# A change to a kernel

A Trainium2 kernel in Tile for eight cores. Each change is traced through the code before it is run; then its result is given, and at the end why.

## The inputs

From the reference program:

~~~python
D_MODEL = 1024
BATCH = 1
SEQ = 512
DEPTH = 1
DEC_BATCH = 1
DEC_SEQ = 256
PAST_LEN = 128
DA_HEADS = 4
DA_HEAD_DIM = 64
DA_V_DIM = 2 * DA_HEAD_DIM
DA_WIDTH = DA_HEADS * DA_V_DIM
Q_BLOCK = 128
T5_BUCKETS = 32
T5_MAX_DIST = 128
GRID_W = 64
NA_HEADS = 8
NA_HEAD_DIM = 64
NA_WIDTH = NA_HEADS * NA_HEAD_DIM
NA_ROWS_MAX = 8
NA_COLS = 16
SPLIT_SIZES = (
    DA_HEADS * 2 * DA_HEAD_DIM,
    DA_HEADS * 2 * DA_HEAD_DIM,
    DA_WIDTH,
    DA_WIDTH,
    NA_WIDTH,
    NA_WIDTH,
    NA_WIDTH,
    NA_WIDTH,
    2 * D_MODEL,
)
IN_WIDTH = 4 * DA_WIDTH + 4 * NA_WIDTH + 2 * D_MODEL
NORM_EPS = 1e-6
SUBLN_EPS = 1e-5
kernel_name = "gated_diffattn_natten_encoder"
_drawn_inputs = setup_float32
def setup_float32(seed: int = 0) -> dict:
    key = jax.random.key(0)
    ks = jax.random.split(key, 15)
    def nrm(k, shape, scale):
        return jax.random.normal(k, shape, jnp.float32) * scale
    return {
        "x_prompt": nrm(ks[0], (BATCH, SEQ, D_MODEL), 1.0),
        "x_sample": nrm(ks[1], (DEC_BATCH, DEC_SEQ, D_MODEL), 1.0),
        "t5_rel_bias": nrm(ks[2], (T5_BUCKETS, DA_HEADS), 0.5),
        "pre_norm_w": 1.0 + nrm(ks[3], (DEPTH, D_MODEL), 0.05),
        "post_norm_w": 1.0 + nrm(ks[4], (DEPTH, D_MODEL), 0.05),
        "w_in": nrm(ks[5], (DEPTH, D_MODEL, IN_WIDTH), D_MODEL ** -0.5),
        "lambda_q1": nrm(ks[6], (DEPTH, DA_HEAD_DIM), 0.1),
        "lambda_k1": nrm(ks[7], (DEPTH, DA_HEAD_DIM), 0.1),
        "lambda_q2": nrm(ks[8], (DEPTH, DA_HEAD_DIM), 0.1),
        "lambda_k2": nrm(ks[9], (DEPTH, DA_HEAD_DIM), 0.1),
        "subln_w": 1.0 + nrm(ks[10], (DEPTH, DA_V_DIM), 0.05),
        "na_rpb": nrm(ks[11], (DEPTH, NA_HEADS, 2 * NA_ROWS_MAX - 1, 2 * NA_COLS - 1), 0.5),
        "w_o_diff": nrm(ks[12], (DEPTH, DA_WIDTH, D_MODEL), DA_WIDTH ** -0.5),
        "w_o_na": nrm(ks[13], (DEPTH, NA_WIDTH, D_MODEL), NA_WIDTH ** -0.5),
        "w_out": nrm(ks[14], (DEPTH, D_MODEL, D_MODEL), D_MODEL ** -0.5),
    }
def setup_float32(seed=0):
    import zlib
    import numpy as np
    out = dict(_drawn_inputs(seed))
    spreads = {}
    factors = {'lambda_q1': 3.009, 'lambda_k2': 8.0}
    for name, (base, spread) in spreads.items():
        noise = np.random.default_rng([zlib.crc32(name.encode()), seed]).standard_normal(out[name].shape)
        drawn = base * np.exp(spread * noise) if base else spread * noise
        out[name] = jnp.asarray(drawn.astype(out[name].dtype))
    for name, factor in factors.items():
        out[name] = (out[name] * factor).astype(out[name].dtype)
    return out
def setup_inputs():
    return {k: jnp.asarray(v).astype(jnp.bfloat16) for k, v in setup_float32(0).items()}
~~~

## The kernel

This version passes the check below.

~~~python
import numpy as np
import ml_dtypes
import concourse.bass as bass
from concourse import mybir
F32 = mybir.dt.float32
BF16 = mybir.dt.bfloat16
ALU = mybir.AluOpType
ACTF = mybir.ActivationFunctionType
GROUPS = [list(range(8))]
NEG = -1.0e30
NORM_EPS = 1e-6
SUBLN_EPS = 1e-5
LAM_INIT = 0.2
def input_shard_spec():
    return {}
def _bucket_onehot():
    rel = np.arange(1024) - 511
    nb, max_exact = 16, 8
    ret = np.where(rel > 0, nb, 0)
    n = np.abs(rel)
    nf = np.maximum(n, 1).astype(np.float32)
    large = max_exact + (
        np.log(nf / np.float32(max_exact)) / np.float32(np.log(128 / max_exact)) * np.float32(nb - max_exact)
    ).astype(np.int32)
    large = np.minimum(large, nb - 1)
    bucket = ret + np.where(n < max_exact, n, large)
    return (bucket[None, :] == np.arange(32)[:, None]).astype(ml_dtypes.bfloat16)
def _col_mask():
    cq = ((127 - np.arange(128)) % 64)[:, None]
    ck = np.arange(64)[None, :]
    start = np.clip(cq - 8, 0, 48)
    return np.where((ck >= start) & (ck < start + 16), 0.0, NEG).astype(np.float32)
def _constants():
    eye = np.eye(128, dtype=np.float32)
    return np.concatenate([eye, eye[::-1], _col_mask()], axis=1).astype(ml_dtypes.bfloat16)
def _selectors():
    rows = []
    for c in range(8):
        da = 1.0 if c < 4 else 0.0
        na = 1.0 - da
        rows.append([da, na, da / 128.0, da * SUBLN_EPS + na, 0.5 * (1.0 - LAM_INIT) * da, 0.5 * na, -LAM_INIT * da + na, 0.0])
    return np.array(rows, np.float32)
def kernel(tc, ins, outs):
    nc = tc.nc
    V, S, P, T, Y = nc.vector, nc.scalar, nc.gpsimd, nc.tensor, nc.sync
    xs = [ins["x_prompt"], ins["x_sample"]]
    w_in = ins["w_in"]
    onehot_d = nc.inline_tensor(_bucket_onehot(), name="bucket_onehot")
    const_d = nc.inline_tensor(_constants(), name="const_table")
    sel_d = nc.inline_tensor(_selectors(), name="core_sel")
    flat_d = nc.dram_tensor("flat_bias", [16, 1024], BF16)
    ET = mybir.EngineType
    with (
        tc.sbuf_pool(name="const", bufs=1) as cp,
        tc.sbuf_pool(name="work", bufs=3) as wp,
        tc.psum_pool(name="ps", bufs=1) as pp,
        tc.manual_schedule(engines={ET.PE, ET.SP, ET.Activation, ET.DVE, ET.Pool}),
    ):
        nbuf = {"s": 3, "p": 2, "f": 2, "m": 1}
        def psum(tag, name, shape=(128, 512), dtype=F32):
            return pp.tile(list(shape), dtype, tag=tag, name=name, bufs=nbuf[tag])
        xt = [cp.tile([128, 1024], BF16, name=f"x{t}") for t in range(6)]
        wt = [cp.tile([128, 8, 128], BF16, name=f"wt{b}") for b in range(4)]
        wg = cp.tile([128, 8, 256], BF16, name="wg")
        def load_x(t):
            src = xs[0][0, t * 128:(t + 1) * 128, :] if t < 4 else xs[1][0, (t - 4) * 128:(t - 3) * 128, :]
            Y.dma_start(out=xt[t][:], in_=src)
        def load_w(b):
            Y.dma_start(out=wt[b][:], in_=w_in[0, :, bass.ds(base + b * 512, 128)].rearrange("(k p) c -> p k c", p=128))
        ctab = cp.tile([128, 320], BF16, name="ctab")
        S.dma_start(out=ctab[:], in_=const_d[:, :])
        ident, aident, mask = ctab[:, 0:128], ctab[:, 128:256], ctab[:, 256:320]
        wrow = cp.tile([9, 128], BF16, name="wrow")
        S.dma_start(out=wrow[0:8, :], in_=ins["pre_norm_w"][0, :].rearrange("(k p) -> k p", p=128))
        S.dma_start(out=wrow[8:9, :], in_=ins["subln_w"][0:1, :])
        t5 = cp.tile([32, 4], BF16, name="t5")
        S.dma_start(out=t5[:], in_=ins["t5_rel_bias"][:, :])
        onehot = cp.tile([32, 1024], BF16, name="onehot")
        S.dma_start(out=onehot[:], in_=onehot_d[:, :])
        for t in range(4):
            load_x(t)
        pid = Y.partition_id()
        base = (pid // 4) * 2048 + (pid % 4) * 128
        load_w(1)
        load_w(0)
        load_x(4)
        load_x(5)
        warm = cp.tile([128, 512], BF16, name="warm")
        V.memset(warm[:], 0.0)
        rp = cp.tile([8, 1024], BF16, name="rp")
        V.memset(rp[:], 0.0)
        onecol = cp.tile([128, 1], BF16, name="onecol")
        V.memset(onecol[:], 1.0)
        mhalf = cp.tile([128, 8], F32, name="mhalf")
        V.memset(mhalf[:], -0.5)
        gpid = P.partition_id()
        sel = cp.tile([128, 8], F32, name="sel")
        P.dma_start(out=sel[:], in_=sel_d[bass.ds(gpid, 1), :].to_broadcast([128, 8]))
        P.dma_start(
            out=rp[:, 48:48 + 960].rearrange("h (r c) -> h r c", c=64)[:, :, 0:31],
            in_=ins["na_rpb"][0, :, :, :],
        )
        QZ = [cp.tile([128, 768], BF16, name=f"QZ{m}") for m in range(2)]
        P.memset(QZ[0][64:128, :], 0.0)
        P.memset(QZ[1][0:64, :], 0.0)
        lam_in = cp.tile([128, 4, 64], BF16, name="lam_in")
        def load_lambda():
            for i, k in enumerate(["lambda_q1", "lambda_k1", "lambda_q2", "lambda_k2"]):
                P.dma_start(out=lam_in[:, i, :], in_=ins[k][0:1, :].to_broadcast([128, 64]))
        wps = psum("m", "warm_ps")
        def warmup(n):
            for i in range(n):
                T.matmul(wps[:], warm[:, 0:128], warm[:], start=True, stop=True)
        warmup(5)
        identf = cp.tile([128, 128], F32, name="identf")
        V.tensor_copy(identf[:], ident)
        t5d = cp.tile([32, 8], BF16, name="t5d")
        V.tensor_copy(t5d[:].rearrange("b (h m) -> b h m", m=2), t5[:].unsqueeze(2).to_broadcast([32, 4, 2]))
        wcol_ps = psum("f", "wcol_ps", (128, 1024), BF16)
        T.transpose(wcol_ps[:, 0:9], wrow[:, :], ident[0:9, 0:9])
        wcol = cp.tile([128, 9], F32, name="wcol")
        V.tensor_copy(wcol[:], wcol_ps[:, 0:9])
        flat = cp.tile([8, 1024], BF16, name="flat")
        fps = []
        for i in range(2):
            fp = psum("f", "fp")
            T.matmul(fp[0:8, :], t5d[:], onehot[:, i * 512:(i + 1) * 512], start=True, stop=True)
            fps.append(fp)
        S.activation(flat[:, 0:512], fps[0][0:8, :], ACTF.Copy)
        S.activation(flat[:, 512:1024], fps[1][0:8, :], ACTF.Copy)
        Y.dma_start(out=flat_d[0:8, :], in_=flat[:])
        Y.dma_start(out=flat_d[8:16, :], in_=rp[:])
        load_w(2)
        load_w(3)
        E = [cp.tile([128, 896], BF16, name=f"E{m}") for m in range(2)]
        for m in range(2):
            row = flat_d[bass.ds(pid * 2 + m, 1), :]
            Y.dma_start(out=E[m][:], in_=bass.AP(row.tensor, row.offset, [[1, 128], [1, 896]]))
        Y.dma_start(out=wg[:], in_=w_in[0, :, bass.ds(pid * 256 + 4096, 256)].rearrange("(k p) c -> p k c", p=128))
        isDA, isNA, msA, msB = sel[:, 0:1], sel[:, 1:2], sel[:, 2:3], sel[:, 3:4]
        hT = cp.tile([128, 8, 768], BF16, name="hT")
        ss = cp.tile([128, 6], F32, name="ss")
        rstd = cp.tile([128, 6], F32, name="rstd")
        junkA = cp.tile([128, 1024], BF16, name="junkA")
        junkV = cp.tile([128, 1024], BF16, name="junkV")
        Rb = cp.tile([128, 768], F32, name="Rb")
        tps = {}
        def xpose(t):
            g, i = t // 2, t % 2
            if i == 0:
                tps[g] = [psum("sp"[h], "tp", (128, 4, 256), BF16) for h in range(2)]
            for kt in range(8):
                T.transpose(tps[g][kt // 4][:, kt % 4, i * 128:(i + 1) * 128], xt[t][:, kt * 128:(kt + 1) * 128], ident)
        def xevac_v(g):
            V.tensor_tensor(
                hT[:, 0:4, g * 256:(g + 1) * 256], tps[g][0][:], wcol[:, 0:4].unsqueeze(2).to_broadcast([128, 4, 256]), ALU.mult
            )
        def xevac_s(g):
            for k in range(4):
                S.activation(hT[:, 4 + k, g * 256:(g + 1) * 256], tps[g][1][:, k, :], ACTF.Copy, scale=wcol[:, 4 + k:5 + k])
        def stat_s(t):
            S.activation(junkA[:], xt[t][:], ACTF.Square, accum_out=ss[:, t:t + 1])
        def stat_v(t):
            V.tensor_tensor_reduce(junkV[:], xt[t][:], xt[t][:], 1.0, 0.0, ALU.mult, ALU.add, ss[:, t:t + 1])
        def rpow(g):
            sl = slice(2 * g, 2 * g + 2)
            P.tensor_scalar(rstd[:, sl], ss[:, sl], 1.0 / 1024, NORM_EPS, ALU.mult, ALU.add)
            P.tensor_tensor(rstd[:, sl], rstd[:, sl], mhalf[:, 0:2], ALU.pow)
        def bcast_rstd(g):
            rb = psum("f", "rb", (128, 256))
            for i in range(2):
                T.transpose(rb[:, i * 128:(i + 1) * 128], rstd[:, 2 * g + i:2 * g + i + 1].to_broadcast([128, 128]), identf[:])
            V.tensor_copy(Rb[:, g * 256:(g + 1) * 256], rb[:])
        KT = cp.tile([128, 768], BF16, name="KT")
        Vm = [[cp.tile([128, 2, 128], BF16, name=f"V{m}_{p}") for p in range(3)] for m in range(2)]
        zs = cp.tile([128, 768], BF16, name="zs")
        sg = cp.tile([128, 8, 2, 96], BF16, name="sg")
        def proj(lhs, lo, n):
            ps = psum("f", "proj")
            for kt in range(8):
                T.matmul(ps[:, 0:n], lhs(kt), hT[:, kt, lo:lo + n], start=kt == 0, stop=kt == 7)
            return ps
        def qproj(lo, n):
            ps = proj(lambda kt: wt[0][:, kt, :], lo, n)
            for m in range(2):
                r = slice(64 * m, 64 * m + 64)
                V.scalar_tensor_tensor(
                    QZ[m][r, lo:lo + n].rearrange("p (t q) -> p t q", q=128)[:, :, ::-1],
                    ps[r, 0:n].rearrange("p (t q) -> p t q", q=128), 0.125,
                    Rb[r, lo:lo + n].rearrange("p (t q) -> p t q", q=128), ALU.mult, ALU.mult)
        def kproj(lo, n):
            ps = proj(lambda kt: wt[1][:, kt, :], lo, n)
            V.tensor_tensor(KT[:, lo:lo + n], ps[:, 0:n], Rb[:, lo:lo + n], ALU.mult)
        def vproj(p):
            ps = psum("f", "vps", (128, 2, 128))
            for i in range(2):
                t = 2 * p + i
                for kt in range(8):
                    T.matmul(ps[:, i, :], hT[:, kt, t * 128:(t + 1) * 128], wt[2][:, kt, :], start=kt == 0, stop=kt == 7)
            v0, v1 = Vm[0][p], Vm[1][p]
            V.tensor_tensor(v0[:], ps[:], rstd[:, 2 * p:2 * p + 2].unsqueeze(2).to_broadcast([128, 2, 128]), ALU.mult)
            P.tensor_scalar(v1[:, :, 0:64], v0[:, :, 0:64], isDA, None, ALU.mult)
            P.tensor_copy(v1[:, :, 64:128], v0[:, :, 64:128])
            P.tensor_scalar(v0[:, :, 64:128], v0[:, :, 64:128], isDA, None, ALU.mult)
        def zproj(lo, n):
            ps = proj(lambda kt: wt[3][:, kt, :], lo, n)
            zf = wp.tile([128, 512], F32, name="zf", bufs=2)
            zt = wp.tile([128, 512], F32, name="zt", bufs=2)
            V.tensor_tensor(zf[:, 0:n], ps[:, 0:n], Rb[:, lo:lo + n], ALU.mult)
            S.activation(zt[:, 0:n], zf[:, 0:n], ACTF.Tanh, scale=0.5)
            V.scalar_tensor_tensor(zs[:, lo:lo + n], zt[:, 0:n], 1.0, zf[:, 0:n], ALU.add, ALU.mult)
        def gproj(i, lo, n):
            ns = n // 64 if lo < 512 else 8
            ps = proj(lambda kt: wg[:, kt, i * 128:(i + 1) * 128], lo, n)
            gf = wp.tile([128, 512], F32, name="gf", bufs=2)
            V.tensor_tensor(gf[:, 0:n], ps[:, 0:n], Rb[:, lo:lo + n], ALU.mult)
            gt = wp.tile([128, 512], F32, name="gt", bufs=2)
            S.activation(gt[:, 0:n], gf[:, 0:n], ACTF.Tanh, scale=0.5)
            dst = sg[:, lo // 64:lo // 64 + ns, i, 0:64] if lo < 512 else sg[:, :, i, 64:96]
            P.tensor_scalar(dst, gt[:, 0:n].rearrange("p (s q) -> p s q", s=ns), 0.5, 0.5, ALU.mult, ALU.add)
        ozT = cp.tile([128, 8, 96], BF16, name="ozT")
        units = [(t, m) for t in range(6) for m in range(2)]
        state = {}
        PTs = {}
        def pe_s(u):
            t, m = units[u]
            k0, nk = (0, 512) if t < 4 else (512, 256)
            sp = psum("s", "sp")
            T.matmul(sp[:, 0:nk], QZ[m][:, t * 128:(t + 1) * 128], KT[:, k0:k0 + nk], start=True, stop=True)
            state[u] = sp
        def dve_max(u):
            t, m = units[u]
            nk = 512 if t < 4 else 256
            e0 = 384 - 128 * (t if t < 4 else t - 4)
            sp = state[u]
            nm = wp.tile([128, 1], F32, name="nm", bufs=4)
            V.tensor_tensor_reduce(sp[:, 0:nk], sp[:, 0:nk], E[m][:, e0:e0 + nk], -1.0, 3.0e38, ALU.add, ALU.min, nm[:])
            state[u] = (sp, nm)
        def act_exp(u):
            t, m = units[u]
            nk = 512 if t < 4 else 256
            sp, nm = state[u]
            pr = wp.tile([128, 512], BF16, name="pr", bufs=4)
            sm = wp.tile([128, 1], F32, name="sm", bufs=4)
            S.activation(pr[:, 0:nk], sp[:, 0:nk], ACTF.Exp, bias=nm[:], scale=-1.0, accum_out=sm[:])
            state[u] = (pr, sm)
        def dve_diag(u):
            t, m = units[u]
            pr, sm = state[u]
            rc = wp.tile([128, 1], F32, name="rc", bufs=4)
            V.reciprocal(rc[:], sm[:])
            dg = wp.tile([128, 128], BF16, name="dg", bufs=4)
            if m == 0:
                V.tensor_scalar(dg[:], aident, rc[:], None, ALU.mult)
            else:
                V.tensor_scalar(dg[:], aident, rc[:], s1[:], ALU.mult, ALU.mult)
            state[u] = (pr, dg)
        def pe_t(u):
            t, m = units[u]
            g, i = t // 2, t % 2
            pr, dg = state[u]
            if g not in PTs:
                PTs[g] = wp.tile([128, 2, 4, 256], BF16, name="PT", bufs=2)
            nkt = 4 if t < 4 else 2
            pt = psum("p", "pt", (128, 4, 128))
            for kt in range(nkt):
                T.matmul(pt[:, kt, :], pr[:, kt * 128:(kt + 1) * 128], dg[:], start=True, stop=True)
            state[u] = (pt, nkt, PTs[g][:, m, 0:nkt, i * 128:(i + 1) * 128])
        def ev_pt(u, eng):
            pt, nkt, dst = state.pop(u)
            if eng is S:
                S.activation(dst, pt[:, 0:nkt, :], ACTF.Copy)
            else:
                V.tensor_copy(dst, pt[:, 0:nkt, :])
        gstate = {}
        def pv(g):
            PT = PTs[g]
            nkt = 4 if g < 2 else 2
            kb = 0 if g < 2 else 4
            mt = psum("m", "op")
            op = mt[:, 0:256]
            for m in range(2):
                for kt in range(nkt):
                    T.matmul(op, Vm[m][(kb + kt) // 2][:, (kb + kt) % 2, :], PT[:, m, kt, :], start=m == 0 and kt == 0, stop=m == 1 and kt == nkt - 1)
            sq = wp.tile([128, 256], BF16, name="sq", bufs=2)
            S.activation(sq[:], op, ACTF.Square)
            u = wp.tile([128, 256], F32, name="u", bufs=2)
            V.scalar_tensor_tensor(u[:], op, wh[:], zs[:, g * 256:(g + 1) * 256], ALU.mult, ALU.mult)
            gstate[g] = (mt, sq, u)
        def post1(g):
            mt, sq, u = gstate[g]
            for i in range(2):
                T.matmul(mt[:, 256 + i:257 + i], sq[:, i * 128:(i + 1) * 128], onecol[:], start=True, stop=True)
            ms = wp.tile([128, 2], F32, name="ms", bufs=2)
            V.tensor_scalar(ms[:], mt[:, 256:258], msA, msB, ALU.mult, ALU.add)
            rs = wp.tile([128, 2], F32, name="rs", bufs=2)
            P.tensor_tensor(rs[:], ms[:], mhalf[:, 0:2], ALU.pow)
            gstate[g] = (mt, rs, u)
        def post2(g):
            mt, rs, u = gstate.pop(g)
            for i in range(2):
                T.transpose(mt[:, 256 + i * 128:384 + i * 128], rs[:, i:i + 1].to_broadcast([128, 128]), identf[:])
            if g < 2:
                dst, n = ozT[:, 4 * g:4 * g + 4, 0:64], 4
            else:
                dst, n = ozT[:, :, 64:96], 8
            V.tensor_tensor(dst, u[:].rearrange("p (s q) -> p s q", s=n), mt[:, 256:512].rearrange("p (s q) -> p s q", s=n), ALU.mult)
        stat_s(0)
        xpose(0)
        stat_v(1)
        xpose(1)
        rpow(0)
        xevac_v(0)
        xevac_s(0)
        stat_s(2)
        xpose(2)
        stat_v(3)
        xpose(3)
        rpow(1)
        bcast_rstd(0)
        xevac_v(1)
        xevac_s(1)
        bcast_rstd(1)
        load_lambda()
        lsum = cp.tile([128, 2], F32, name="lsum")
        ljunk = cp.tile([128, 64], F32, name="ljunk")
        lexp = cp.tile([128, 2], F32, name="lexp")
        nl = cp.tile([128, 1], F32, name="nl")
        s1 = cp.tile([128, 1], F32, name="s1")
        wh = cp.tile([128, 1], F32, name="wh")
        maskI = cp.tile([128, 64], BF16, name="maskI")
        V.tensor_scalar(wh[:], wcol[:, 8:9], sel[:, 4:5], sel[:, 5:6], ALU.mult, ALU.add)
        V.tensor_scalar(maskI[:], mask, isNA, None, ALU.mult)
        kproj(0, 512)
        qproj(0, 256)
        for m in range(2):
            Ev = E[m][:].rearrange("p (j c) -> p j c", c=64)
            V.tensor_tensor(Ev, Ev, maskI[:].unsqueeze(1).to_broadcast([128, 14, 64]), ALU.add)
        for u in range(3):
            pe_s(u)
        stat_s(4)
        dve_max(0)
        act_exp(0)
        qproj(256, 256)
        for i in range(2):
            V.tensor_tensor_reduce(
                ljunk[:], lam_in[:, 2 * i, :], lam_in[:, 2 * i + 1, :], 1.0, 0.0, ALU.mult, ALU.add, lsum[:, i:i + 1]
            )
        S.activation(lexp[:], lsum[:], ACTF.Exp)
        dve_max(1)
        act_exp(1)
        xpose(4)
        xpose(5)
        V.tensor_tensor(nl[:], lexp[:, 1:2], lexp[:, 0:1], ALU.subtract)
        V.tensor_scalar(s1[:], nl[:], isDA, sel[:, 6:7], ALU.mult, ALU.add)
        dve_diag(0)
        xevac_v(2)
        xevac_s(2)
        stat_v(5)
        rpow(2)
        fill = {
            0: [lambda: vproj(0)],
            1: [lambda: bcast_rstd(2), lambda: vproj(1)],
            2: [lambda: zproj(0, 256)],
            3: [lambda: qproj(512, 256)],
            4: [lambda: kproj(512, 256)],
            5: [lambda: zproj(256, 256)],
            6: [lambda: vproj(2)],
            7: [lambda: zproj(512, 256)],
            9: [lambda: gproj(0, 512, 256)],
            10: [lambda: gproj(1, 512, 256)],
        }
        for u in range(12):
            if u + 1 < 12:
                dve_diag(u + 1)
            pe_t(u)
            if u + 3 < 12:
                pe_s(u + 3)
            ev_pt(u, S)
            if u + 2 < 12:
                dve_max(u + 2)
                act_exp(u + 2)
            for f in fill.get(u, []):
                f()
            if u in (4, 8, 11):
                pv((u - 3) // 4)
            if u in (5, 9):
                post1((u - 5) // 4)
            if u in (6, 10):
                post2((u - 6) // 4)
        gproj(0, 0, 256)
        post1(2)
        gproj(0, 256, 256)
        post2(2)
        wo = [cp.tile([128, 4, 1024], BF16, name=f"wo{i}") for i in range(2)]
        Y.dma_start(out=wo[0][:], in_=ins["w_o_diff"][0].rearrange("(k p) c -> p k c", p=128))
        Y.dma_start(out=wo[1][:], in_=ins["w_o_na"][0].rearrange("(k p) c -> p k c", p=128))
        wout = [cp.tile([128, 4, 1024], BF16, name=f"wout{i}") for i in range(2)]
        Y.dma_start(out=wout[0][:], in_=ins["w_out"][0, 0:512, :].rearrange("(k p) c -> p k c", p=128))
        Y.dma_start(out=wout[1][:], in_=ins["w_out"][0, 512:1024, :].rearrange("(k p) c -> p k c", p=128))
        postw = cp.tile([96, 1024], BF16, name="postw")
        Y.dma_start(out=postw[:], in_=ins["post_norm_w"][0:1, :].to_broadcast([96, 1024]))
        xo = cp.tile([96, 1024], BF16, name="xo")
        Y.dma_start(out=xo[0:64, :], in_=xs[0][0, bass.ds(pid * 64, 64), :])
        Y.dma_start(out=xo[64:96, :], in_=xs[1][0, bass.ds(pid * 32, 32), :])
        ozr = cp.tile([128, 8, 96], BF16, name="ozr")
        sgr = cp.tile([128, 8, 2, 96], BF16, name="sgr")
        with tc.collective(replica_groups=GROUPS, shared_outs=[ozr[:], sgr[:]], sems=2) as cc:
            inc2 = cc.remote_dma_broadcast_einops(ozr[:], ozT[:], remote_sem=cc.sems[0], rearrange="R p S f -> S p R f")
            gproj(1, 0, 512)
            inc = cc.remote_dma_broadcast_einops(
                sgr[:].rearrange("p r i f -> p r (i f)"), sg[:].rearrange("p s i f -> p s (i f)"),
                remote_sem=cc.sems[1], rearrange="R p S f -> S p R f")
            cc.wait_inc(cc.sems[0], inc2, acquire=[ozr[:]])
            cc.wait_inc(cc.sems[1], inc, acquire=[sgr[:]])
        mT = [cp.tile([128, 4, 96], BF16, name=f"mT{i}") for i in range(2)]
        for jb in range(2):
            t1 = wp.tile([128, 4, 96], BF16, name="t1", bufs=2)
            t2 = wp.tile([128, 4, 96], BF16, name="t2", bufs=2)
            for b, tt in ((0, t1), (1, t2)):
                yp = psum("pf"[b], "yp", (128, 4, 96))
                for jj in range(4):
                    j = jb * 4 + jj
                    for kt in range(4):
                        T.matmul(yp[:, jj, :], wo[b][:, kt, j * 128:(j + 1) * 128], ozr[:, b * 4 + kt, :], start=kt == 0, stop=kt == 3)
                gsel = sgr[:, 4 * b + 2 * jb:4 * b + 2 * jb + 2, :, :].rearrange("p r i f -> p (r i) f")
                V.tensor_tensor(tt[:], yp[:], gsel, ALU.mult)
            V.tensor_tensor(mT[jb][:], t1[:], t2[:], ALU.add)
        os_ = [psum("s", "ot") for _ in range(2)]
        ssq = cp.tile([96, 2], F32, name="ssq")
        ojunk = cp.tile([96, 1024], F32, name="ojunk")
        for kt in range(8):
            for h in range(2):
                T.matmul(os_[h][0:96, :], mT[kt // 4][:, kt % 4, :], wout[kt // 4][:, kt % 4, h * 512:(h + 1) * 512], start=kt == 0, stop=kt == 7)
        for h in range(2):
            S.activation(ojunk[:, h * 512:(h + 1) * 512], os_[h][0:96, :], ACTF.Square, accum_out=ssq[:, h:h + 1])
        sst = cp.tile([96, 1], F32, name="sst")
        V.tensor_tensor(sst[:], ssq[:, 0:1], ssq[:, 1:2], ALU.add)
        V.tensor_scalar(sst[:], sst[:], 1.0 / 1024, NORM_EPS, ALU.mult, ALU.add)
        ro = cp.tile([96, 1], F32, name="ro")
        P.tensor_tensor(ro[:], sst[:], mhalf[0:96, 0:1], ALU.pow)
        y = cp.tile([96, 1024], BF16, name="y")
        yt = cp.tile([96, 1024], BF16, name="yt")
        for h in range(2):
            c = slice(h * 512, h * 512 + 512)
            V.scalar_tensor_tensor(yt[:, c], os_[h][0:96, :], ro[:], postw[:, c], ALU.mult, ALU.mult)
            V.tensor_tensor(y[:, c], yt[:, c], xo[:, c], ALU.add)
        every = cp.tile([96, 8, 1024], BF16, name="every")
        with tc.collective(replica_groups=GROUPS, shared_outs=[every[:]], sems=1) as cc:
            inc = cc.remote_dma_broadcast_einops(every[:], y[:], remote_sem=cc.sems[0], repeat="R p f -> S p R f")
            cc.wait_inc(cc.sems[0], inc, acquire=[every[:]])
        Y.dma_start(out=outs[0][0].rearrange("(c p) f -> p c f", p=64), in_=every[0:64, :, :])
        S.dma_start(out=outs[1][0].rearrange("(c p) f -> p c f", p=32), in_=every[64:96, :, :])
~~~

## The check

Each version is built for the chip and then run in the instruction-level simulator with its race detector on. The run must end, and the outputs must be finite and agree with the reference within bounds. A version can fail by a data race, a semaphore race, a deadlock, NaN or inf, wrong values, a read of memory that it has not written, or a refusal by the build. The simulator fills memory that was never written with NaN and refuses most reads of bytes that still belong to an earlier tile. Tile gives a tile its slot at its first write; tiles of one tag take their slots in the order in which the code first writes them, while other ready work may be reordered; a deadlock over slots is found when the kernel is built.

## Change 1, to the kernel above

~~~diff
--- before.py
+++ after.py
@@ -68,75 +68,77 @@
         def load_w(b):
             Y.dma_start(out=wt[b][:], in_=w_in[0, :, bass.ds(base + b * 512, 128)].rearrange("(k p) c -> p k c", p=128))
         ctab = cp.tile([128, 320], BF16, name="ctab")
+        t5 = cp.tile([32, 4], BF16, name="t5")
+        onehot = cp.tile([32, 1024], BF16, name="onehot")
+        wrow = cp.tile([9, 128], BF16, name="wrow")
+        lam_in = cp.tile([128, 4, 64], BF16, name="lam_in")
+        rp = cp.tile([8, 1024], BF16, name="rp")
+        sel = cp.tile([128, 8], F32, name="sel")
         S.dma_start(out=ctab[:], in_=const_d[:, :])
         ident, aident, mask = ctab[:, 0:128], ctab[:, 128:256], ctab[:, 256:320]
-        wrow = cp.tile([9, 128], BF16, name="wrow")
-        S.dma_start(out=wrow[0:8, :], in_=ins["pre_norm_w"][0, :].rearrange("(k p) -> k p", p=128))
-        S.dma_start(out=wrow[8:9, :], in_=ins["subln_w"][0:1, :])
-        t5 = cp.tile([32, 4], BF16, name="t5")
         S.dma_start(out=t5[:], in_=ins["t5_rel_bias"][:, :])
-        onehot = cp.tile([32, 1024], BF16, name="onehot")
         S.dma_start(out=onehot[:], in_=onehot_d[:, :])
         for t in range(4):
             load_x(t)
         pid = Y.partition_id()
         base = (pid // 4) * 2048 + (pid % 4) * 128
         load_w(1)
-        load_w(0)
-        load_x(4)
-        load_x(5)
         warm = cp.tile([128, 512], BF16, name="warm")
         V.memset(warm[:], 0.0)
-        rp = cp.tile([8, 1024], BF16, name="rp")
         V.memset(rp[:], 0.0)
         onecol = cp.tile([128, 1], BF16, name="onecol")
         V.memset(onecol[:], 1.0)
         mhalf = cp.tile([128, 8], F32, name="mhalf")
         V.memset(mhalf[:], -0.5)
-        gpid = P.partition_id()
-        sel = cp.tile([128, 8], F32, name="sel")
-        P.dma_start(out=sel[:], in_=sel_d[bass.ds(gpid, 1), :].to_broadcast([128, 8]))
+        P.dma_start(out=wrow[0:8, :], in_=ins["pre_norm_w"][0, :].rearrange("(k p) -> k p", p=128))
         P.dma_start(
             out=rp[:, 48:48 + 960].rearrange("h (r c) -> h r c", c=64)[:, :, 0:31],
             in_=ins["na_rpb"][0, :, :, :],
         )
+        P.dma_start(out=wrow[8:9, :], in_=ins["subln_w"][0:1, :])
+        gpid = P.partition_id()
+        P.dma_start(out=sel[:], in_=sel_d[bass.ds(gpid, 1), :].to_broadcast([128, 8]))
+        for i, k in enumerate(["lambda_q1", "lambda_k1", "lambda_q2", "lambda_k2"]):
+            P.dma_start(out=lam_in[:, i, :], in_=ins[k][0:1, :].to_broadcast([128, 64]))
         QZ = [cp.tile([128, 768], BF16, name=f"QZ{m}") for m in range(2)]
-        P.memset(QZ[0][64:128, :], 0.0)
-        P.memset(QZ[1][0:64, :], 0.0)
-        lam_in = cp.tile([128, 4, 64], BF16, name="lam_in")
-        def load_lambda():
-            for i, k in enumerate(["lambda_q1", "lambda_k1", "lambda_q2", "lambda_k2"]):
-                P.dma_start(out=lam_in[:, i, :], in_=ins[k][0:1, :].to_broadcast([128, 64]))
         wps = psum("m", "warm_ps")
         def warmup(n):
             for i in range(n):
                 T.matmul(wps[:], warm[:, 0:128], warm[:], start=True, stop=True)
-        warmup(5)
+        warmup(8)
+        V.memset(QZ[0][64:128, :], 0.0)
+        V.memset(QZ[1][0:64, :], 0.0)
         identf = cp.tile([128, 128], F32, name="identf")
         V.tensor_copy(identf[:], ident)
         t5d = cp.tile([32, 8], BF16, name="t5d")
-        V.tensor_copy(t5d[:].rearrange("b (h m) -> b h m", m=2), t5[:].unsqueeze(2).to_broadcast([32, 4, 2]))
-        wcol_ps = psum("f", "wcol_ps", (128, 1024), BF16)
-        T.transpose(wcol_ps[:, 0:9], wrow[:, :], ident[0:9, 0:9])
         wcol = cp.tile([128, 9], F32, name="wcol")
-        V.tensor_copy(wcol[:], wcol_ps[:, 0:9])
         flat = cp.tile([8, 1024], BF16, name="flat")
-        fps = []
-        for i in range(2):
-            fp = psum("f", "fp")
-            T.matmul(fp[0:8, :], t5d[:], onehot[:, i * 512:(i + 1) * 512], start=True, stop=True)
-            fps.append(fp)
-        S.activation(flat[:, 0:512], fps[0][0:8, :], ACTF.Copy)
-        S.activation(flat[:, 512:1024], fps[1][0:8, :], ACTF.Copy)
-        Y.dma_start(out=flat_d[0:8, :], in_=flat[:])
-        Y.dma_start(out=flat_d[8:16, :], in_=rp[:])
-        load_w(2)
-        load_w(3)
         E = [cp.tile([128, 896], BF16, name=f"E{m}") for m in range(2)]
-        for m in range(2):
-            row = flat_d[bass.ds(pid * 2 + m, 1), :]
-            Y.dma_start(out=E[m][:], in_=bass.AP(row.tensor, row.offset, [[1, 128], [1, 896]]))
-        Y.dma_start(out=wg[:], in_=w_in[0, :, bass.ds(pid * 256 + 4096, 256)].rearrange("(k p) c -> p k c", p=128))
+        def make_wcol():
+            wcol_ps = psum("f", "wcol_ps", (128, 1024), BF16)
+            T.transpose(wcol_ps[:, 0:9], wrow[:, :], ident[0:9, 0:9])
+            V.tensor_copy(wcol[:], wcol_ps[:, 0:9])
+        def bias_rows():
+            V.tensor_copy(t5d[:].rearrange("b (h m) -> b h m", m=2), t5[:].unsqueeze(2).to_broadcast([32, 4, 2]))
+            for i in range(2):
+                fp = psum("f", "fp")
+                T.matmul(fp[0:8, :], t5d[:], onehot[:, i * 512:(i + 1) * 512], start=True, stop=True)
+                if i == 0:
+                    V.tensor_copy(flat[:, 0:512], fp[0:8, :])
+                else:
+                    S.activation(flat[:, 512:1024], fp[0:8, :], ACTF.Copy)
+            Y.dma_start(out=flat_d[0:8, :], in_=flat[:])
+            Y.dma_start(out=flat_d[8:16, :], in_=rp[:])
+        def rest_of_loads():
+            load_w(0)
+            load_x(4)
+            load_x(5)
+            for m in range(2):
+                row = flat_d[bass.ds(pid * 2 + m, 1), :]
+                Y.dma_start(out=E[m][:], in_=bass.AP(row.tensor, row.offset, [[1, 128], [1, 896]]))
+            load_w(2)
+            load_w(3)
+            Y.dma_start(out=wg[:], in_=w_in[0, :, bass.ds(pid * 256 + 4096, 256)].rearrange("(k p) c -> p k c", p=128))
         isDA, isNA, msA, msB = sel[:, 0:1], sel[:, 1:2], sel[:, 2:3], sel[:, 3:4]
         hT = cp.tile([128, 8, 768], BF16, name="hT")
         ss = cp.tile([128, 6], F32, name="ss")
@@ -167,7 +169,7 @@
             P.tensor_scalar(rstd[:, sl], ss[:, sl], 1.0 / 1024, NORM_EPS, ALU.mult, ALU.add)
             P.tensor_tensor(rstd[:, sl], rstd[:, sl], mhalf[:, 0:2], ALU.pow)
         def bcast_rstd(g):
-            rb = psum("f", "rb", (128, 256))
+            rb = psum("m", "rb", (128, 256))
             for i in range(2):
                 T.transpose(rb[:, i * 128:(i + 1) * 128], rstd[:, 2 * g + i:2 * g + i + 1].to_broadcast([128, 128]), identf[:])
             V.tensor_copy(Rb[:, g * 256:(g + 1) * 256], rb[:])
@@ -182,15 +184,17 @@
             return ps
         def qproj(lo, n):
             ps = proj(lambda kt: wt[0][:, kt, :], lo, n)
-            for m in range(2):
-                r = slice(64 * m, 64 * m + 64)
-                V.scalar_tensor_tensor(
-                    QZ[m][r, lo:lo + n].rearrange("p (t q) -> p t q", q=128)[:, :, ::-1],
-                    ps[r, 0:n].rearrange("p (t q) -> p t q", q=128), 0.125,
-                    Rb[r, lo:lo + n].rearrange("p (t q) -> p t q", q=128), ALU.mult, ALU.mult)
+            def ev():
+                for m in range(2):
+                    r = slice(64 * m, 64 * m + 64)
+                    V.scalar_tensor_tensor(
+                        QZ[m][r, lo:lo + n].rearrange("p (t q) -> p t q", q=128)[:, :, ::-1],
+                        ps[r, 0:n].rearrange("p (t q) -> p t q", q=128), 0.125,
+                        Rb[r, lo:lo + n].rearrange("p (t q) -> p t q", q=128), ALU.mult, ALU.mult)
+            return [ev]
         def kproj(lo, n):
             ps = proj(lambda kt: wt[1][:, kt, :], lo, n)
-            V.tensor_tensor(KT[:, lo:lo + n], ps[:, 0:n], Rb[:, lo:lo + n], ALU.mult)
+            return [lambda: V.tensor_tensor(KT[:, lo:lo + n], ps[:, 0:n], Rb[:, lo:lo + n], ALU.mult)]
         def vproj(p):
             ps = psum("f", "vps", (128, 2, 128))
             for i in range(2):
@@ -198,26 +202,34 @@
                 for kt in range(8):
                     T.matmul(ps[:, i, :], hT[:, kt, t * 128:(t + 1) * 128], wt[2][:, kt, :], start=kt == 0, stop=kt == 7)
             v0, v1 = Vm[0][p], Vm[1][p]
-            V.tensor_tensor(v0[:], ps[:], rstd[:, 2 * p:2 * p + 2].unsqueeze(2).to_broadcast([128, 2, 128]), ALU.mult)
-            P.tensor_scalar(v1[:, :, 0:64], v0[:, :, 0:64], isDA, None, ALU.mult)
-            P.tensor_copy(v1[:, :, 64:128], v0[:, :, 64:128])
-            P.tensor_scalar(v0[:, :, 64:128], v0[:, :, 64:128], isDA, None, ALU.mult)
+            def ev():
+                V.tensor_tensor(v0[:], ps[:], rstd[:, 2 * p:2 * p + 2].unsqueeze(2).to_broadcast([128, 2, 128]), ALU.mult)
+                P.tensor_scalar(v1[:, :, 0:64], v0[:, :, 0:64], isDA, None, ALU.mult)
+                P.tensor_copy(v1[:, :, 64:128], v0[:, :, 64:128])
+                P.tensor_scalar(v0[:, :, 64:128], v0[:, :, 64:128], isDA, None, ALU.mult)
+            return [ev]
         def zproj(lo, n):
             ps = proj(lambda kt: wt[3][:, kt, :], lo, n)
             zf = wp.tile([128, 512], F32, name="zf", bufs=2)
             zt = wp.tile([128, 512], F32, name="zt", bufs=2)
-            V.tensor_tensor(zf[:, 0:n], ps[:, 0:n], Rb[:, lo:lo + n], ALU.mult)
-            S.activation(zt[:, 0:n], zf[:, 0:n], ACTF.Tanh, scale=0.5)
-            V.scalar_tensor_tensor(zs[:, lo:lo + n], zt[:, 0:n], 1.0, zf[:, 0:n], ALU.add, ALU.mult)
+            def ev():
+                V.tensor_tensor(zf[:, 0:n], ps[:, 0:n], Rb[:, lo:lo + n], ALU.mult)
+                S.activation(zt[:, 0:n], zf[:, 0:n], ACTF.Tanh, scale=0.5)
+            return [ev, lambda: V.scalar_tensor_tensor(zs[:, lo:lo + n], zt[:, 0:n], 1.0, zf[:, 0:n], ALU.add, ALU.mult)]
         def gproj(i, lo, n):
             ns = n // 64 if lo < 512 else 8
             ps = proj(lambda kt: wg[:, kt, i * 128:(i + 1) * 128], lo, n)
             gf = wp.tile([128, 512], F32, name="gf", bufs=2)
-            V.tensor_tensor(gf[:, 0:n], ps[:, 0:n], Rb[:, lo:lo + n], ALU.mult)
             gt = wp.tile([128, 512], F32, name="gt", bufs=2)
-            S.activation(gt[:, 0:n], gf[:, 0:n], ACTF.Tanh, scale=0.5)
             dst = sg[:, lo // 64:lo // 64 + ns, i, 0:64] if lo < 512 else sg[:, :, i, 64:96]
-            P.tensor_scalar(dst, gt[:, 0:n].rearrange("p (s q) -> p s q", s=ns), 0.5, 0.5, ALU.mult, ALU.add)
+            def ev():
+                V.tensor_tensor(gf[:, 0:n], ps[:, 0:n], Rb[:, lo:lo + n], ALU.mult)
+                S.activation(gt[:, 0:n], gf[:, 0:n], ACTF.Tanh, scale=0.5)
+                P.tensor_scalar(dst, gt[:, 0:n].rearrange("p (s q) -> p s q", s=ns), 0.5, 0.5, ALU.mult, ALU.add)
+            return [ev]
+        def now(stages):
+            for f in stages:
+                f()
         ozT = cp.tile([128, 8, 96], BF16, name="ozT")
         units = [(t, m) for t in range(6) for m in range(2)]
         state = {}
@@ -233,23 +245,26 @@
             nk = 512 if t < 4 else 256
             e0 = 384 - 128 * (t if t < 4 else t - 4)
             sp = state[u]
-            nm = wp.tile([128, 1], F32, name="nm", bufs=4)
+            nm = wp.tile([128, 1], F32, name="nm", bufs=5)
             V.tensor_tensor_reduce(sp[:, 0:nk], sp[:, 0:nk], E[m][:, e0:e0 + nk], -1.0, 3.0e38, ALU.add, ALU.min, nm[:])
             state[u] = (sp, nm)
         def act_exp(u):
             t, m = units[u]
             nk = 512 if t < 4 else 256
             sp, nm = state[u]
-            pr = wp.tile([128, 512], BF16, name="pr", bufs=4)
-            sm = wp.tile([128, 1], F32, name="sm", bufs=4)
+            pr = wp.tile([128, 512], BF16, name="pr", bufs=5)
+            sm = wp.tile([128, 1], F32, name="sm", bufs=5)
             S.activation(pr[:, 0:nk], sp[:, 0:nk], ACTF.Exp, bias=nm[:], scale=-1.0, accum_out=sm[:])
             state[u] = (pr, sm)
+        def dve_recip(u):
+            pr, sm = state[u]
+            rc = wp.tile([128, 1], F32, name="rc", bufs=5)
+            V.reciprocal(rc[:], sm[:])
+            state[u] = (pr, rc)
         def dve_diag(u):
             t, m = units[u]
-            pr, sm = state[u]
-            rc = wp.tile([128, 1], F32, name="rc", bufs=4)
-            V.reciprocal(rc[:], sm[:])
-            dg = wp.tile([128, 128], BF16, name="dg", bufs=4)
+            pr, rc = state[u]
+            dg = wp.tile([128, 128], BF16, name="dg", bufs=5)
             if m == 0:
                 V.tensor_scalar(dg[:], aident, rc[:], None, ALU.mult)
             else:
@@ -284,15 +299,15 @@
                     T.matmul(op, Vm[m][(kb + kt) // 2][:, (kb + kt) % 2, :], PT[:, m, kt, :], start=m == 0 and kt == 0, stop=m == 1 and kt == nkt - 1)
             sq = wp.tile([128, 256], BF16, name="sq", bufs=2)
             S.activation(sq[:], op, ACTF.Square)
-            u = wp.tile([128, 256], F32, name="u", bufs=2)
-            V.scalar_tensor_tensor(u[:], op, wh[:], zs[:, g * 256:(g + 1) * 256], ALU.mult, ALU.mult)
-            gstate[g] = (mt, sq, u)
+            gstate[g] = (mt, sq)
         def post1(g):
-            mt, sq, u = gstate[g]
+            mt, sq = gstate[g]
             for i in range(2):
                 T.matmul(mt[:, 256 + i:257 + i], sq[:, i * 128:(i + 1) * 128], onecol[:], start=True, stop=True)
             ms = wp.tile([128, 2], F32, name="ms", bufs=2)
             V.tensor_scalar(ms[:], mt[:, 256:258], msA, msB, ALU.mult, ALU.add)
+            u = wp.tile([128, 256], F32, name="u", bufs=2)
+            V.scalar_tensor_tensor(u[:], mt[:, 0:256], wh[:], zs[:, g * 256:(g + 1) * 256], ALU.mult, ALU.mult)
             rs = wp.tile([128, 2], F32, name="rs", bufs=2)
             P.tensor_tensor(rs[:], ms[:], mhalf[:, 0:2], ALU.pow)
             gstate[g] = (mt, rs, u)
@@ -305,23 +320,24 @@
             else:
                 dst, n = ozT[:, :, 64:96], 8
             V.tensor_tensor(dst, u[:].rearrange("p (s q) -> p s q", s=n), mt[:, 256:512].rearrange("p (s q) -> p s q", s=n), ALU.mult)
+        make_wcol()
         stat_s(0)
         xpose(0)
         stat_v(1)
         xpose(1)
         rpow(0)
+        bias_rows()
+        rest_of_loads()
         xevac_v(0)
         xevac_s(0)
-        stat_s(2)
         xpose(2)
-        stat_v(3)
         xpose(3)
-        rpow(1)
         bcast_rstd(0)
         xevac_v(1)
         xevac_s(1)
-        bcast_rstd(1)
-        load_lambda()
+        stat_s(2)
+        stat_v(3)
+        rpow(1)
         lsum = cp.tile([128, 2], F32, name="lsum")
         ljunk = cp.tile([128, 64], F32, name="ljunk")
         lexp = cp.tile([128, 2], F32, name="lexp")
@@ -331,66 +347,93 @@
         maskI = cp.tile([128, 64], BF16, name="maskI")
         V.tensor_scalar(wh[:], wcol[:, 8:9], sel[:, 4:5], sel[:, 5:6], ALU.mult, ALU.add)
         V.tensor_scalar(maskI[:], mask, isNA, None, ALU.mult)
-        kproj(0, 512)
-        qproj(0, 256)
-        for m in range(2):
-            Ev = E[m][:].rearrange("p (j c) -> p j c", c=64)
-            V.tensor_tensor(Ev, Ev, maskI[:].unsqueeze(1).to_broadcast([128, 14, 64]), ALU.add)
-        for u in range(3):
-            pe_s(u)
-        stat_s(4)
-        dve_max(0)
-        act_exp(0)
-        qproj(256, 256)
         for i in range(2):
             V.tensor_tensor_reduce(
                 ljunk[:], lam_in[:, 2 * i, :], lam_in[:, 2 * i + 1, :], 1.0, 0.0, ALU.mult, ALU.add, lsum[:, i:i + 1]
             )
         S.activation(lexp[:], lsum[:], ACTF.Exp)
+        V.tensor_tensor(nl[:], lexp[:, 1:2], lexp[:, 0:1], ALU.subtract)
+        V.tensor_scalar(s1[:], nl[:], isDA, sel[:, 6:7], ALU.mult, ALU.add)
+        def add_mask(m):
+            Ev = E[m][:].rearrange("p (j c) -> p j c", c=64)
+            V.tensor_tensor(Ev, Ev, maskI[:].unsqueeze(1).to_broadcast([128, 14, 64]), ALU.add)
+        k1 = kproj(0, 256)
+        bcast_rstd(1)
+        now(k1)
+        now(kproj(256, 256))
+        now(qproj(0, 256))
+        xpose(4)
+        for u in range(3):
+            pe_s(u)
+        add_mask(0)
+        dve_max(0)
+        act_exp(0)
+        add_mask(1)
+        xpose(5)
+        q2 = qproj(256, 256)
         dve_max(1)
         act_exp(1)
-        xpose(4)
-        xpose(5)
-        V.tensor_tensor(nl[:], lexp[:, 1:2], lexp[:, 0:1], ALU.subtract)
-        V.tensor_scalar(s1[:], nl[:], isDA, sel[:, 6:7], ALU.mult, ALU.add)
+        now(q2)
+        xevac_v(2)
+        dve_recip(0)
+        dve_max(2)
         dve_diag(0)
-        xevac_v(2)
+        act_exp(2)
         xevac_s(2)
+        pe_s(3)
+        stat_s(4)
+        dve_recip(1)
         stat_v(5)
+        dve_diag(1)
         rpow(2)
         fill = {
-            0: [lambda: vproj(0)],
-            1: [lambda: bcast_rstd(2), lambda: vproj(1)],
+            0: [lambda: vproj(0), lambda: qproj(512, 256)],
+            1: [lambda: vproj(1), lambda: kproj(512, 256)],
             2: [lambda: zproj(0, 256)],
-            3: [lambda: qproj(512, 256)],
-            4: [lambda: kproj(512, 256)],
-            5: [lambda: zproj(256, 256)],
-            6: [lambda: vproj(2)],
-            7: [lambda: zproj(512, 256)],
+            3: [],
+            4: [lambda: zproj(256, 256)],
+            5: [lambda: vproj(2)],
+            6: [lambda: zproj(512, 256)],
+            7: [],
+            8: [],
             9: [lambda: gproj(0, 512, 256)],
             10: [lambda: gproj(1, 512, 256)],
+            11: [lambda: gproj(0, 0, 256)],
         }
+        pending = []
         for u in range(12):
-            if u + 1 < 12:
-                dve_diag(u + 1)
+            ready, pending = pending, []
             pe_t(u)
+            if u + 2 < 12:
+                dve_recip(u + 2)
             if u + 3 < 12:
-                pe_s(u + 3)
+                dve_max(u + 3)
+            if u + 2 < 12:
+                dve_diag(u + 2)
             ev_pt(u, S)
-            if u + 2 < 12:
-                dve_max(u + 2)
-                act_exp(u + 2)
-            for f in fill.get(u, []):
-                f()
+            if u + 3 < 12:
+                act_exp(u + 3)
+            if u == 1:
+                bcast_rstd(2)
+            for st in ready:
+                st[0]()
+                if len(st) > 1:
+                    pending.append(st[1:])
+            if u + 4 < 12:
+                pe_s(u + 4)
             if u in (4, 8, 11):
                 pv((u - 3) // 4)
             if u in (5, 9):
                 post1((u - 5) // 4)
             if u in (6, 10):
                 post2((u - 6) // 4)
-        gproj(0, 0, 256)
+            for f in fill.get(u, []):
+                pending.append(f())
+        for st in pending:
+            now(st)
+        gproj_a = gproj(0, 256, 256)
         post1(2)
-        gproj(0, 256, 256)
+        now(gproj_a)
         post2(2)
         wo = [cp.tile([128, 4, 1024], BF16, name=f"wo{i}") for i in range(2)]
         Y.dma_start(out=wo[0][:], in_=ins["w_o_diff"][0].rearrange("(k p) c -> p k c", p=128))
@@ -407,7 +450,7 @@
         sgr = cp.tile([128, 8, 2, 96], BF16, name="sgr")
         with tc.collective(replica_groups=GROUPS, shared_outs=[ozr[:], sgr[:]], sems=2) as cc:
             inc2 = cc.remote_dma_broadcast_einops(ozr[:], ozT[:], remote_sem=cc.sems[0], rearrange="R p S f -> S p R f")
-            gproj(1, 0, 512)
+            now(gproj(1, 0, 512))
             inc = cc.remote_dma_broadcast_einops(
                 sgr[:].rearrange("p r i f -> p r (i f)"), sg[:].rearrange("p s i f -> p s (i f)"),
                 remote_sem=cc.sems[1], rearrange="R p S f -> S p R f")
~~~

### Trace

1. Hunks, in order.
 - Tile declarations move up. `wrow` loads go from the S queue to the P queue; `sel` and lambda loads are reordered on P; `load_w(0)`, `load_x(4)` and `load_x(5)` move later; warmup goes 5 to 8; QZ memsets go from P to V.
 - `make_wcol`, `bias_rows` and `rest_of_loads` become functions; `flat`'s first half is copied by V.
 - `rb` moves from tag f (2 banks) to tag m (1 bank).
 - `qproj`, `kproj`, `vproj`, `zproj` and `gproj` return evacuation stages; `now` runs them.
 - `nm`, `pr`, `sm`, `rc` and `dg` go from 4 to 5 bufs; `dve_recip` is split off `dve_diag`.
 - `u` moves from `pv` to `post1`.
 - The prologue is reordered: `xpose(4)` comes before `pe_s(0..2)` and `xpose(5)` after; `kproj` is split in two.
 - The main loop runs one unit further ahead, with a `pending` list.
 - The last gproj calls are wrapped.

2. Early loads. `wrow[0:8]` and `wrow[8:9]` are both written by P DMAs before `make_wcol` transposes `wrow[:, :]`. `V.memset(rp[:], 0.0)` still precedes the `na_rpb` DMA into `rp`. `sel` is loaded before its first reader (`wh`). All four `lam_in` rows load before the `lsum` reductions. The QZ zero halves are [64:128] of QZ[0] and [0:64] of QZ[1], and `qproj` writes the other halves, so every QZ byte has a writer. Dtypes match (bf16 to bf16, fp32 to fp32), so no DMA casts.

3. Do `rest_of_loads` and `bias_rows` circle? Y now holds x0..x3, w1, then the `flat_d` writes, w0, x4, x5, E, w2, w3, wg. The `flat_d` writes wait on `flat`, which needs `t5` and `onehot` (S queue) and PE work. That PE work comes after `make_wcol`, `xpose(0)` and `xpose(1)`, which need only ctab, wrow, x0 and x1. Nothing ahead of `flat` needs w0, x4 or x5. The E reads of `flat_d` stay after both writes in code, which is what Tile's tracking needs; the row read ends at 127+895 = 1022, inside 1024. In `bias_rows` the third f tile (`fp`, i=1) waits for `wcol_ps`, whose V copy is already behind it in code. No cycle.

4. Tag m, one bank: `warm_ps`, rb(0), rb(1), rb(2) at u==1, then `mt` of pv(0) at u=4, pv(1) at 8, pv(2) at 11. Each rb is freed by the `V.tensor_copy` that follows its transposes. `mt` frees at post2: u=6, u=10, and after the loop. Every next write comes after the earlier tile's last reader. rb(1) sits between k1's matmuls and k1's evacuation: its DVE copy does not wait on k1's evacuation, and k1 reads Rb[0:256], already written by rb(0).

5. Tag s, three banks, is the place most likely to lock. First writes: tps[0][0] (xpose 0), tps[1][0] (xpose 2), tps[2][0] (xpose 4), then sp0, sp1, sp2. sp0 takes the bank freed by `xevac_v(0)`, sp1 the bank freed by `xevac_v(1)`. tps[2][0] is held until `xevac_v(2)`, which needs `xpose(5)`, and on PE that comes after `pe_s(2)`. Does sp2 then wait for something behind itself? Under strict rotation it would wait on tps[2][0] and lock. But slots are taken from a pool of free slots at the first write. sp0 frees at `act_exp(0)`, which needs `add_mask(0)`, `dve_max(0)` and `pe_s(0)`. DVE's order there is `qproj` evacuation, `add_mask(0)`, `dve_max(0)`, with no `xevac_v(2)` in front. So sp2 takes sp0's bank, PE proceeds to `xpose(5)`, and `xevac_v(2)` can run. E[0] arrives over Y independently of all this.

6. After that, `pe_s(3)` needs a bank: tps[2][0] frees at `xevac_v(2)` or sp1 at `act_exp(1)`, both earlier in their queues and independent of `pe_s(3)`. In the loop, at u=0 `dve_max(3)` and `act_exp(3)` precede `pe_s(4)` in code. At u=7 `pe_s(11)` is written, and at u=8 `dve_max(11)` reads it. Live sp tiles never need a fourth bank.

7. Tag p: tps[2][1] takes a bank freed by `xevac_s(0)`. pt0 uses the bank freed by `xevac_s(1)`, pt1 the one freed by `xevac_s(2)`. Those ACT evacuations precede `ev_pt(0)`, so no wait runs backwards.

8. The `state[u]` chain: (sp,nm), (pr,sm), (pr,rc), (pr,dg). Units 0 and 1 go through recip and diag before the loop. Unit 2 has max and exp before the loop, recip and diag at u=0, `pe_t(2)` at u=2. Unit 3: `pe_s` before the loop, max and exp at u=0, recip and diag at u=1, `pe_t` at u=3. Unit 11: `pe_s` at u=7, max and exp at u=8, recip and diag at u=9, `pe_t` at 11. No unit skips a form. At most four `pr` tiles are needed against five slots. `s1` is written before `dve_diag(1)`.

9. `pending`. u=0 issues vproj(0) and qproj(512): two f banks. At u=1 `bcast_rstd(2)` precedes both evacuations, so Rb[512:768] is written before use; then vproj(1) and kproj(512) take the freed banks. kproj evacuates at u=2. `pe_s(8)`, the first reader of columns 512 and up, comes at u=4. hT group 2 is evacuated before the loop, and rpow(2) precedes it too.

10. zproj(0): matmul u=2, first stage u=3, second stage u=4; `post1(0)` reads zs[0:256] at u=5. zproj(256): 4, 5, 6; read at u=9. zproj(512): 6, 7, 8; read after the loop. vproj(1) evacuates at u=2 for pv(0) at u=4. vproj(2) is issued at u=5 and evacuated at u=6, for pv(2) at u=11. gproj(0,0,256) from u=11 is drained by `for st in pending: now(st)`, and gproj_a by its own `now`. Each closure captures variables of its own call, so no late-binding mix-up of `ps`, `lo` or `n`.

11. `post1` writes mt[:,256:258] with start=True before V reads mt[:,0:256] for `u`. The Trainium skill's PSUM page says such a matmul clears written bits, not data, over the bank; the op group has already stopped and nothing accumulates on it again, so the values survive. Could post2's PE transposes collide with V's read of that bank, as `rs` depends on `ms` alone? Both touch one tile's bank from two engines, and Tile serializes such same-bank pairs.

12. Input coverage for the split kproj: hT groups 0 and 1 are evacuated before `k1`, `bcast_rstd(1)` precedes `kproj(256, 256)`, and KT[0:512] is complete before `pe_s(0)`. `q2` is evacuated before `pe_s(4)` reads QZ columns 256 and up. Every sg block (i=0: 0:256, 256:512, sample; i=1: sample, 0:512) is written before the sg broadcast.

13. Weighing: the riskiest new access is sp2 in `pe_s(2)`, between the two halves of tps[2]. It closes through `act_exp(0)` freeing sp0's bank. The residue is only how the free slot is chosen. No other fault stands, so a pass is the forecast.

Verdict before the run: it passes the check (chance of passing: 85 in 100).

### Result

The version passed the check.

## Why change 1 passed

A near version deadlocked:

~~~text
concourse.bass_interp.DeadlockException: Deadlock detected!
Tile rb_443 (needed by I-444, InstMatmult from kernel.py::174) is waiting for a slot of tag 'f' of pool 'ps' (bufs=2); all of that tag's slots are held by proj_419, vps_402.
If the tiles on a line above must be live at the same time, raise bufs= for their tag or give some of them another tag.
Core 0, ins I-445, InstMatmult from kernel.py::174 deadlocked waiting for instruction I-444, InstMatmult from kernel.py::174 to start in instruction I-445
Core 0, ins I-446, InstTensorCopy from kernel.py::175 deadlocked waiting for instruction I-444, InstMatmult from kernel.py::174 to complete in instruction I-446
[cut]
~~~

From that version to this one:

~~~diff
--- before.py
+++ after.py
@@ -170,5 +170,5 @@
             P.tensor_tensor(rstd[:, sl], rstd[:, sl], mhalf[:, 0:2], ALU.pow)
         def bcast_rstd(g):
-            rb = psum("f", "rb", (128, 256))
+            rb = psum("m", "rb", (128, 256))
             for i in range(2):
                 T.transpose(rb[:, i * 128:(i + 1) * 128], rstd[:, 2 * g + i:2 * g + i + 1].to_broadcast([128, 128]), identf[:])
~~~

The change returns evacuations as closures, so a projection's PSUM tile stays held after its matmuls. At trip 0 `fill` runs `vproj(0)` and `qproj(512, 256)`; their tiles, `vps` and `proj`, take both banks of tag f, since `nbuf` gives `"f": 2`. Their evacuations wait in `pending` until trip 1.

In trip 1 the line `if u == 1:` calls `bcast_rstd(2)` before `for st in ready:` runs those evacuations. It has to come first, because the evacuation of `qproj(512, 256)` reads `Rb[r, lo:lo + n]`, columns 512 to 767, which this call writes. A third f tile there could get a bank only from evacuations written after it.

`rb = psum("m", "rb", (128, 256))` avoids this. Tag m's one bank is free: rb(1) was released by its `V.tensor_copy`, and `mt` first appears in `pv(0)` at trip 4.

The near version, differing in that one tag, shows the lock: `rb_443` waits for tag 'f' (bufs=2), "held by proj_419, vps_402". The deciding rule is in the message and code: a tile cannot start while its tag's slots are all held, and it locks when their release is written, in an engine's fixed order, behind work that waits for that tile: here DVE's evacuations come behind `rb`'s own `V.tensor_copy`. In the earlier kernel f served too, because each projection evacuated at once.

On a chip. No chip run of this version is shown, and a pass in the simulator leaves that open.

The trace in hindsight. The forecast was right, but the weighing put the main risk on tag s. The near version locked on tag f, at the `bcast_rstd(2)` of trip 1. Step 4 lists rb(2) on tag m with its free bank, and step 9 counts "two f banks" and places the broadcast before both evacuations; together they close the real risk, though neither says what a third f tile would do.



Step 5 rests on slots being drawn from a free pool, which the passing build bears out.

To carry over. When evacuations are deferred past other work, count the PSUM tiles of each tag still held at every new allocation, and check that no release needed by that allocation depends on its result or is written, in an engine's fixed order, behind work that does.
